# A change to a kernel

A Trainium2 kernel in Tile. Each change is traced through the code before it is run; then its result is given, and at the end why.

## The inputs

From the reference program:

~~~python
D_MODEL = 1024
BATCH = 1
SEQ = 1024
DEPTH = 2
DEC_BATCH = 8
DEC_SEQ = 1
PAST_LEN = 8192
PAGE_SIZE = 128
N_MIXERS = 2
N_LRU = (DEPTH + 1) // 2
N_CMOD = DEPTH // 2
D_RNN = D_MODEL
N_RG_BLOCKS = 4
RG_BLOCK = D_RNN // N_RG_BLOCKS
RG_C = 8.0
LRU_CONV = 4
D_CONV = D_MODEL
CMOD_CONV = 31
D_FF = 3 * D_MODEL
FFN_CONV = 3
N_MEM = 256
XA_HEADS = 4
XA_HEAD_DIM = D_MODEL // XA_HEADS
EPS = 1e-6
kernel_name = "hybrid_rglru_conformer_convffn_step"
_first_inputs = setup_inputs
_narrow_inputs = setup_inputs
~~~

The reference program's inputs, by name, type and shape:

~~~text
x_prompt: float32 [1, 1024, 1024]
x_sample: float32 [8, 1, 1024]
state_lru_h: float32 [1, 8, 1024]
state_lru_conv: float32 [1, 8, 3, 1024]
state_cmod_conv: float32 [1, 8, 30, 1024]
state_ffn_conv: float32 [2, 8, 2, 3072]
cache_mem_k: float32 [2, 8, 256, 4, 256]
cache_mem_v: float32 [2, 8, 256, 4, 256]
mem_prompt: float32 [1, 256, 1024]
norm_mix: float32 [2, 1024]
norm_xa: float32 [2, 1024]
norm_ffn: float32 [2, 1024]
norm_final: float32 [1024]
lru_w_in: float32 [1, 1024, 2048]
lru_conv_w: float32 [1, 4, 1024]
lru_conv_b: float32 [1, 1024]
lru_wa: float32 [1, 4, 256, 256]
lru_ba: float32 [1, 1024]
lru_wx: float32 [1, 4, 256, 256]
lru_bx: float32 [1, 1024]
lru_lambda: float32 [1, 1024]
lru_w_out: float32 [1, 1024, 1024]
cm_w_pw1: float32 [1, 1024, 2048]
cm_b_pw1: float32 [1, 2048]
cm_dw_w: float32 [1, 31, 1024]
cm_dw_b: float32 [1, 1024]
cm_ln_g: float32 [1, 1024]
cm_ln_b: float32 [1, 1024]
cm_w_pw2: float32 [1, 1024, 1024]
mem_norm: float32 [2, 1024]
xa_w_q: float32 [2, 1024, 1024]
xa_w_kv: float32 [2, 1024, 2048]
xa_w_o: float32 [2, 1024, 1024]
ffn_w_up: float32 [2, 1024, 6144]
ffn_conv_w: float32 [2, 3, 3072]
ffn_conv_b: float32 [2, 3072]
ffn_w_down: float32 [2, 3072, 1024]
~~~

## The kernel

This version passes the check below. Parts that the changes do not touch are left out, as marked.

~~~python
from contextlib import ExitStack
import concourse.bass as bass
import concourse.tile as tile
from concourse import mybir
from concourse.masks import make_identity
from concourse._compat import with_exitstack
F32 = mybir.dt.float32
F32R = mybir.dt.float32r
AF = mybir.ActivationFunctionType
ALU = mybir.AluOpType
AX = mybir.AxisListType
PSUM = bass.MemoryType.PSUM
P = 128
D = 1024
KD = 8
NP = 1024
NS = 8
T = NP + NS
CH = 344
NCH = 3
NMEM = 256
# ... lines 22 to 26 left out
GS = 4
# ... lines 28 to 39 left out
WK = (0, 1, 2)
LAST = (0, 392, 776, 1032)
NSLOT = 38
NRAW = 3
NPART = 3
LOOK = 2
# ... lines 46 to 55 left out
):
    nc = tc.nc
    ctx.enter_context(tc.manual_schedule())
    V, S, G, PE = nc.vector, nc.scalar, nc.gpsimd, nc.tensor
# ... lines 60 to 72 left out
    def slot(name, shape=None, dt=F32):
        return sp.tile(shape or [P, T], dt, tag="s", name=nm(name))
# ... lines 75 to 82 left out
    def mmt():
        return banks["pool"].tile([P, NCH, 512], F32, tag="mm", name=nm("mm"))
    def qmt():
        return banks["pool"].tile([P, 2, 512], F32, tag="qm", name=nm("qm"))
    def aux():
        return pa.tile([P, 512], F32, tag="aux", name=nm("aux"))
    def v3(t):
        return t.rearrange("p (c t) -> p c t", c=NCH)
    def act(out, in_, func=AF.Copy, **kw):
        return S.activation(out=out, in_=in_, func=func, **kw)
    def tt(e, out, a, b, op):
        return e.tensor_tensor(out=out, in0=a, in1=b, op=op)
    def stt(out, a, sc, b, op0=ALU.mult, op1=ALU.add, **kw):
        return V.scalar_tensor_tensor(out=out, in0=a, scalar=sc, in1=b, op0=op0, op1=op1, **kw)
# ... lines 97 to 103 left out
    V.tensor_reduce(out=diag, in_=ident.rearrange("p (t c) -> p c t", t=4), axis=AX.X, op=ALU.add)
# ... lines 105 to 112 left out
    first = const([P, 1], "first")
    def part_tiles(name, shape=None):
        return (slot(name + "h", shape, F32R), slot(name + "l", shape, F32R))
    def split(parts, src, scale=None):
        h, l = parts
        if scale is None:
            act(h, src)
            tt(V, l, src, f32(h), ALU.subtract)
        else:
            act(h, src, scale=scale)
            stt(l, src, scale, f32(h), ALU.mult, ALU.subtract)
    def parts_of(name, src, e=None):
# ... lines 125 to 128 left out
    order = []
    def w_cols(key, src, nk=KD, n=P):
# ... lines 131 to 154 left out
        for gi in range(24 // GS):
# ... lines 156 to 167 left out
    wstate = {"cur": 0, "raw": 0, "made": 0, "low": 0, "skew": 0, "eng": V, "lim": len(order)}
    wraw, wmade = [], []
    class W:
        def __init__(self, shape):
            self.n = shape[1] // 2
            half = [shape[0], self.n, *shape[2:]]
            self.h = [wp.tile(half, F32R, tag="wh", name=nm("wh"), bufs=2 * NPART) for _ in range(2)]
            self.l = [wp.tile(half, F32R, tag="wl", name=nm("wl"), bufs=2 * NPART) for _ in range(2)]
# ... lines 176 to 178 left out
    def load_raw(n):
        while wstate["raw"] < min(n, len(order)):
            key, shape, src = order[wstate["raw"]]
            t = wp.tile(shape, F32, tag="w", name=nm("w"), bufs=NRAW)
            nc.sync.dma_start(out=t, in_=src)
            wraw.append(t)
            wstate["raw"] += 1
    def prep(n):
        while wstate["made"] < min(wstate["cur"] + n, wstate["lim"]):
            i = wstate["made"]
            load_raw(i + 1 + RAHEAD)
            w = W(order[i][1])
            for j in range(2):
                act(w.h[j], wraw[i][:, j * w.n:(j + 1) * w.n])
            wmade.append(w)
            wstate["made"] += 1
        prep_low(n)
# ... lines 196 to 203 left out
    def getw(key, look=LOOK):
        i = wstate["cur"]
        assert order[i][0] == key, (order[i][0], key)
        prep(1 + look)
        wstate["cur"] += 1
        return wmade[i]
# ... lines 210 to 215 left out
    def mms(ps, w, xs, ks, chunks, hooks=None, first=0, last=None, passes=(0, 1, 2)):
        last = len(xs) - 1 if last is None else last
# ... lines 218 to 226 left out
    def step(ps, w, xs, hooks=None):
        mms(ps, w, xs, range(len(xs)), range(NCH), hooks)
# ... lines 229 to 231 left out
        for key, n in rows:
# ... lines 233 to 238 left out
    def ca(key, m, i=0, n=1):
        return colA[:, m, offA[key] + i:offA[key] + i + n]
    def cb_(key, m, i=0, n=1):
        return colB[:, m, offB[key] + i:offB[key] + i + n]
# ... lines 243 to 245 left out
    S.dma_start(out=colM, in_=cols_m)
# ... lines 247 to 259 left out
    def mem_stats():
# ... lines 261 to 264 left out
        acc = slot("macc", [P, NMEM])
        V.tensor_reduce(out=acc, in_=sq[0].rearrange("p k t -> p t k"), axis=AX.X, op=ALU.add)
# ... lines 267 to 276 left out
    def kv_start(l, mem):
# ... lines 278 to 281 left out
        def half(hf):
# ... lines 283 to 290 left out
    def kv_cols(kv, cc, hooks=()):
        ps = mmt()
# ... lines 293 to 303 left out
        dst = kv.t[cc // 2]
# ... lines 305 to 328 left out
    def kv_head(l, h):
        raw = slot("kvraw", [P, D])
# ... lines 331 to 333 left out
    def norm_tile(st, m, xm, g):
        if m == 0:
            st["acc"] = slot("acc")
            act(st["acc"], xm, AF.Square)
        else:
            q = slot("sq")
            act(q, xm, AF.Square)
            tt(G, st["acc"], st["acc"], q, ALU.add)
        if g is None:
            return None
        parts = part_tiles("xg")
        split(parts, xm, g)
        return parts
    class Rms:
        def __init__(self, *accs):
            self.accs = accs
            self.t = slot("rstd")
        def part(self, c):
            cols = slice(c * CH, (c + 1) * CH)
            a = aux()
            for i, acc in enumerate(self.accs):
                PE.matmul(a[:, 0:CH], ones_mean, acc[:, cols], start=(i == 0), stop=(i == len(self.accs) - 1))
            act(self.t[:, cols], a[:, 0:CH], AF.Sqrt, bias=eps_t)
            V.reciprocal(out=self.t[:, cols], in_=self.t[:, cols])
    def lead(st, todo, hooks={}):
        r = Rms(st["acc"])
        held = None
        for i, ((key, xs), fin) in enumerate(todo):
            ps = mmt()
            w = getw(key)
            hk = {k: list(v) for k, v in hooks.get(i, {}).items()}
            if i == 1:
                for c in range(NCH):
                    hk.setdefault(WK[c], []).insert(0, lambda c=c: r.part(c))
            step(ps, w, xs, hk)
            if i == 0:
                held = (ps, fin)
                continue
            if i == 1:
                held[1](held[0], r.t)
            fin(ps, r.t)
            pump(2 if i < len(todo) - 1 else 0)
        return r.t
    xd = [x_cols] + [dram([KD, P, T], f"xd{i}") for i in range(1, 5)]
    def spill(i, m, xm):
        S.dma_start(out=xd[i][m], in_=xm)
    def reload(i, m):
        t = slot("x")
        nc.sync.dma_start(out=t, in_=xd[i][m])
        return t
    HT = T // 2
    HC = HT // 2
    def qprod(acc, w, x, first, last):
        n = 2 * len(x[0])
        for k in range(n):
            for i, (wi, xi) in enumerate(PASSES):
                for c in range(2):
                    PE.matmul(
                        acc[:, c, 0:HC], w[wi][:, k, :], x[xi][k // 2][:, k % 2, c * HC:(c + 1) * HC],
                        start=first and k == 0 and i == 0, stop=last and k == n - 1 and i == len(PASSES) - 1,
                        skip_group_check=True)
    def hv(t):
        return t.rearrange("p (c t) -> p c t", c=2)
    class Quarters:
        def __init__(self):
            self.y = {}
            self.t = {}
            self.ops = {n: ([None, None], [None, None]) for n in ("b11", "t1", "t2", "b21", "t3", "b22", "t4")}
        def tile(self, m, xm, g):
            for hf in range(2):
# ... lines 404 to 417 stand in the diff
        def high(self, n, i):
            h, l = self.ops[n]
            h[i], l[i] = part_tiles(n, [P, 2, HT])
            act(h[i], self.src(n, i))
        def low(self, n, i):
# ... lines 423 to 467 stand in the diff
            n = 2 * len(self.pairs)
            for key in ("cur", "made", "low"):
                wstate[key] = self.base + n
            wmade.extend([None] * (self.base + n - len(wmade)))
            wstate["lim"] = len(order) if not limits else limits.pop(0)
    st = {}
    xg = []
    def x_tile(m):
        xg.append(norm_tile(st, m, xt[m], ca("mix", m, 0)))
    ms = []
    kv_cols(kv0, 0, [lambda: (x_load(), ms.append(mem_stats())), x_load, lambda: (x_load(), ms[0]())])
    kv_cols(kv0, 1, [lambda: (x_tile(0), x_load(), x_load()), lambda: (x_tile(1), x_load()),
                     lambda: (x_tile(2), x_load()), x_load])
    load_b()
    kt = kv_kt(kv0)
    kv_cols(kv0, 2, [lambda: x_tile(3), lambda: (x_tile(4), kt[0]()), lambda: (x_tile(5), kt[1]()),
                     lambda: (x_tile(6), kt[2]())])
    kv_cols(kv0, 3, [lambda: (x_tile(7), kt[3]())])
# ... lines 486 to 489 left out
    act(sc_[:, 1, :], sc_[:, 0, :], AF.Exp, scale=-1.0)
    V.tensor_scalar(out=sc_[:, 2, :], in0=sc_[:, 1, :], scalar1=1.0, scalar2=None, op0=ALU.add)
    act(sc_[:, 3, :], sc_[:, 2, :], AF.Ln)
    V.tensor_scalar(out=sc_[:, 4, :], in0=sc_[:, 2, :], scalar1=-1.0, scalar2=None, op0=ALU.add)
    tt(V, sc_[:, 4, :], sc_[:, 1, :], sc_[:, 4, :], ALU.subtract)
    V.reciprocal(out=sc_[:, 5, :], in_=sc_[:, 2, :])
    tt(V, sc_[:, 4, :], sc_[:, 4, :], sc_[:, 5, :], ALU.mult)
    tt(V, sc_[:, 3, :], sc_[:, 3, :], sc_[:, 4, :], ALU.add)
    V.tensor_scalar(out=sc_[:, 5, :], in0=lam, scalar1=-1.0, scalar2=0.0, op0=ALU.mult, op1=ALU.max)
    tt(V, sc_[:, 3, :], sc_[:, 3, :], sc_[:, 5, :], ALU.add)
    V.tensor_scalar(out=c8[:, 0, :], in0=sc_[:, 3, :], scalar1=8.0, scalar2=None, op0=ALU.mult)
    V.tensor_scalar(out=c8[:, 1, :], in0=sc_[:, 3, :], scalar1=-8.0, scalar2=None, op0=ALU.mult)
    lru_s = const([P, KD, NS], "lru_s")
    tmp = slot("tmp", [P, KD, NS, 3])
    tt(V, tmp, colA[:, :, offA["stc"]:offA["stc"] + 24].rearrange("p m (b t) -> p m b t", t=3),
       bc(colA[:, :, offA["cw"]:offA["cw"] + 3], 2, [P, KD, NS, 3]), ALU.mult)
    V.tensor_reduce(out=lru_s, in_=tmp, axis=AX.X, op=ALU.add)
    lstash = const([P, KD, 20], "lstash")
    xl, sgm, yl = {}, {}, {}
    def conv_taps(out, src, taps, n):
        for s_, w in taps:
            stt(out[:, s_:n], src[:, 0:n - s_], w, out[:, s_:n])
    late = []
    def flush():
        while late:
            late.pop(0)()
    def rec_fin(j):
        def fin(ps, rstd, mid=None):
            r = slot("rec")
            tt(V, v3(r), ps[:, :, 0:CH], v3(rstd), ALU.mult)
            if mid:
                mid()
            V.tensor_copy(lstash[:, j, 0:11], r[:, NP - 3:T])
            c = slot("cv")
            V.tensor_scalar(out=c, in0=r, scalar1=ca("cw", j, 3), scalar2=ca("cb", j), op0=ALU.mult, op1=ALU.add)
            conv_taps(c, r, [(1, ca("cw", j, 2)), (2, ca("cw", j, 1)), (3, ca("cw", j, 0))], NP)
            tt(V, c[:, NP:T], c[:, NP:T], lru_s[:, j, :], ALU.add)
            late.append(lambda: xl.update({j: parts_of("xl", c)}))
        return fin
    def gate_hooks(b):
        w = getw(("gates", b), look=0)
        hk = {}
        for n in range(4):
            i, d = n // 2, n % 2
            def unit(i=i, d=d):
                j = 2 * b + d
                ps = mmt()
                step(ps, [lambda k, n=n: w[n](i)[:, k, d * P:(d + 1) * P] for n in range(2)], [xl[2 * b], xl[2 * b + 1]])
# ... lines 538 to 540 left out
            hk[GH[n]] = [unit]
        return hk
    def lru_chain(b):
        js = (2 * b, 2 * b + 1)
        a, a2 = {}, {}
        def one():
            for j in js:
                y = yl[j] = slot("y")
                tt(G, y, f32(xl[j][0]), f32(xl[j][1]), ALU.add)
                tt(G, sgm[(1, j)], sgm[(1, j)], y, ALU.mult)
                a[j] = slot("a")
                th = sgm[(0, j)]
                act(a[j], th, AF.Exp, scale=c8[:, 1, j:j + 1])
                act(th, th, AF.Tanh, scale=c8[:, 0, j:j + 1])
                a2[j] = slot("a2")
                act(a2[j], a[j], AF.Square)
        def two():
            for j in js:
                th = sgm[(0, j)]
                stt(th, a2[j], 1.0, th, ALU.add, ALU.mult)
            for j in js:
                act(sgm[(0, j)], sgm[(0, j)], AF.Sqrt)
        def three():
            for j in js:
                u = sgm[(1, j)]
                tt(V, u, u, sgm[(0, j)], ALU.mult)
            for j in js:
                u, y = sgm[(1, j)], yl[j]
                V.tensor_tensor_scan(out=y[:, 0:NP], data0=a[j][:, 0:NP], data1=u[:, 0:NP], initial=0.0,
                                     op0=ALU.mult, op1=ALU.add)
                tt(V, y[:, NP:T], a[j][:, NP:T], ca("sth", j, 0, NS), ALU.mult)
                tt(V, y[:, NP:T], y[:, NP:T], u[:, NP:T], ALU.add)
                V.tensor_copy(lstash[:, j, 11:20], y[:, NP - 1:T])
        return [one, two, three]
    op = {}
    def gate_fin(j):
        def fin(ps, rstd, mid=None):
            g = slot("gate")
            tt(V, v3(g), ps[:, :, 0:CH], v3(rstd), ALU.mult)
            if mid:
                mid()
            act(g, g, AF.Gelu_apprx_tanh)
            def rest():
                tt(V, g, g, yl[j], ALU.mult)
                op[j] = parts_of("op", g)
            late.append(rest)
        return fin
    wstate["skew"] = 1
    rstd = lead(st, [(("r0", xg), rec_fin(0)), (("r1", xg), rec_fin(1))])
    o = [n for n in LRU_ORDER[2:]]
    pieces = []
    while o:
        n = o.pop(0)
        w = getw(n)
        hk, blk = None, None
        if o and o[0][0] == "g":
            blk = int(o.pop(0)[1])
            hk = gate_hooks(blk)
        if len(pieces) == 1:
            hk = hk or {}
            hk.setdefault(0, []).append(pieces.pop(0))
        ps = mmt()
        step(ps, w, xg, hk)
        prep(1 + LOOK)
        def mid():
            flush()
            if pieces:
                pieces.pop(0)()
            if blk is not None:
                pieces.extend(lru_chain(blk))
# ... lines 611 to 617 stand in the diff
        if pair:
            done = [mmt(), mmt()]
            w = [getw(key + (0,), look=1), getw(key + (1,), look=0)]
            for k in range(KD):
                pair(k)
                if k == PQ:
                    prep(1)
                for n in ((0, 2), (1,)):
# ... lines 626 to 632 stand in the diff
                step(ps, getw(key + (m,)), ops, hooks.get(m))
            xm = xs[m]
            tt(V, v3(xm), ps[:, :, 0:CH], v3(xm), ALU.add)
            if quarters:
                quarters.tile(m, xm, g(m))
                norm_tile(st, m, xm, None)
            else:
                xg.append(norm_tile(st, m, xm, g(m)))
# ... lines 641 to 653 stand in the diff
    def cols_to_rows(stash, n, name):
        r = slot(name, [n, D])
        for g in range(2):
            a = aux()
            for i in range(4):
                PE.transpose(a[0:n, i * P:(i + 1) * P], stash[:, 4 * g + i, :], ident)
            act(r[:, g * 512:(g + 1) * 512], a[0:n, :])
        return r
    def lru_states():
        r = cols_to_rows(lstash, 20, "lrows")
        G.dma_start(out=o_lru_conv_p[0, 0], in_=r[0:3, :])
        G.dma_start(out=o_lru_conv_s[0, :, 2, :], in_=r[3:11, :])
# ... lines 666 to 674 stand in the diff
        osm = small("osm", [P, KD, NS])
        class Head:
            def __init__(self, h):
                self.h = h
                self.raw = kv_head(l, h)
                self.mx, self.p, self.PT, self.x2 = {}, {}, {}, {}
            def KVh(self):
                self.kv = part_tiles("kvp", [P, D])
                act(self.kv[0], self.raw)
            def KVl(self):
                tt(V, self.kv[1], self.raw, f32(self.kv[0]), ALU.subtract)
            def S(self, i):
                a = aux()
                for t in range(2):
                    c0 = (2 * i + t) * P
                    for n, (qi, ki) in enumerate(PASSES):
                        for d in range(2):
                            PE.matmul(a[:, t * 256:(t + 1) * 256], q[2 * self.h + d][qi][:, c0:c0 + P],
# ... lines 693 to 697 left out
                V.tensor_scalar(out=mx[:, 1, :], in0=mx[:, 0, :], scalar1=-ISQ, scalar2=None, op0=ALU.mult)
# ... lines 699 to 701 left out
                for t in range(2):
                    act(p[:, t, :], av[:, t, :], AF.Exp, scale=ISQ, bias=mx[:, 1, t:t + 1],
                        accum_out=mx[:, 2, t:t + 1])
            def N(self, i, e=G):
                mx, p = self.mx.pop(i), self.p[i]
                V.reciprocal(out=mx[:, 3, :], in_=mx[:, 2, :])
                for t in range(2):
                    e.tensor_scalar(out=p[:, t, :], in0=p[:, t, :], scalar1=mx[:, 3, t:t + 1], scalar2=0.0,
                                    op0=ALU.mult, op1=ALU.add)
            def T(self, i):
                if i % 2 == 0:
                    self.PT[i // 2] = part_tiles("PT", [P, 2, 512])
                p = self.p.pop(i)
# ... lines 715 to 721 left out
                tt(V, d[1], av, f32(d[0]), ALU.subtract)
            def Vp(self, dd, hf):
                m = 2 * self.h + dd
                spilled = self.h < 2
                if hf == 0:
                    o[m] = slot("of", [P, NP]) if spilled else part_tiles("o")
                a = aux()
                for mc in range(2):
                    for n, (vi, pi) in enumerate(PASSES):
# ... lines 731 to 733 left out
                if spilled:
                    act(o[m][:, hf * 512:(hf + 1) * 512], a)
                    if hf == 1:
                        S.dma_start(out=od[m], in_=o[m])
                else:
                    d = [x_[:, hf * 512:(hf + 1) * 512] for x_ in o[m]]
                    act(d[0], a)
                    tt(V, d[1], a, f32(d[0]), ALU.subtract)
# ... lines 742 to 813 left out
        def q_fin(m):
            def fin(ps, rstd):
                t = slot("qf")
                tt(V, v3(t), ps[:, :, 0:CH], v3(rstd), ALU.mult)
                q8[m] = small("q8", [P, NS])
                V.tensor_copy(q8[m], t[:, NP:T])
                hi, lo = q[m] = part_tiles("q")
                act(hi, t)
                if m % 2 and m > 1:
                    H[m // 2].KVl()
                tt(V, lo, t, f32(hi), ALU.subtract)
            return fin
        H = {}
# ... lines 827 to 832 left out
        def hooksA(h):
            f = H[h]
            hk = {2: [lambda: f.S(0)], 3: [lambda: f.S(1)], 4: [lambda: f.N(0), lambda: f.S(2)],
                  5: [lambda: f.N(1), lambda: f.T(0), lambda: f.X2k(0)], 6: [lambda: f.S(3), lambda: f.N(2)],
                  7: [lambda: f.T(1), lambda: f.N(3)]}
            if h >= 1:
                e = H[h - 1]
                hk = merge({2: [e.X3]}, hk, {5: [e.X5a]})
            return hk
        def hooksB(h):
            f = H[h]
            hk = {0: [lambda: H.update({h + 1: Head(h + 1)})], 1: [f.X1, lambda: f.X2q(0)], 2: [lambda: f.T(2)],
# ... lines 845 to 848 left out
            if h >= 1:
                e = H[h - 1]
                hk = merge({3: [e.X4]}, hk, {5: [e.X5b], 6: [e.X6]})
# ... lines 852 to 857 left out
        for m in range(KD):
# ... lines 859 to 861 left out
            hk = {}
            if h >= 0:
                pk = {PK[m % 2]: [lambda: prep(LOOK)]}
                hk = merge(hooksA(h), pk) if m % 2 == 0 else merge(pk, hooksB(h))
            if m == 1:
                hk = {3: [lambda: H.update({0: Head(0)})], 7: [lambda: H[0].KVh(), lambda: H[0].KVl()]}
                hk = merge({WK[c]: [lambda c=c: r.part(c)] for c in range(NCH)}, hk)
# ... lines 869 to 876 left out
        raws = [slot("oraw") for m in range(4)]
# ... lines 878 to 882 left out
        def o_lo(m):
            h, lo = o[m]
# ... lines 885 to 891 left out
        ps0 = mmt()
        w0 = getw(("o", l, 0), look=0)
        ops = [o.get(m) for m in range(KD)]
        e.Vp(1, 1)
        run(ps0, w0, 4)
        ps1 = mmt()
        w1 = getw(("o", l, 1), look=0)
        run(ps1, w1, 4)
        f.X1()
        o_hi(0)
        f.S(0)
# ... lines 903 to 908 left out
        run(ps0, w0, 5)
        o_hi(1)
        f.S(1)
        o_lo(1)
        run(ps1, w1, 5)
        f.N(0, V)
        e.X3()
        o_hi(2)
        f.S(2)
        o_lo(2)
        f.N(1, V)
        run(ps0, w0, 0)
        f.T(0)
        run(ps1, w1, 0)
        f.S(3)
        run(ps0, w0, 1)
        f.N(2, V)
        f.T(1)
        o_hi(3)
        run(ps1, w1, 1)
# ... lines 929 to 932 left out
        run(ps0, w0, 2)
        f.N(3, V)
        f.T(2)
        f.X2b(0, 1)
        f.Vp(1, 0)
        run(ps1, w1, 2)
        f.T(3)
# ... lines 940 to 942 left out
        run(ps0, w0, 3)
        f.Vp(0, 1)
        f.X3()
        run(ps1, w1, 3)
        e.X6()
        f.Vp(1, 1)
        prep(LOOK - 1)
        ops = [o[m] for m in range(KD)]
        run(ps0, w0, 6)
        f.X4()
        run(ps1, w1, 6)
        run(ps0, w0, 7)
        f.X5b()
        run(ps1, w1, 7)
        f.X6()
        for m in range(KD):
            d = [x_[:, NP:T] for x_ in o[m]]
            V.tensor_copy(d[0], osm[:, m, :])
# ... lines 961 to 967 stand in the diff
    def ffn_states_load():
        sin["F"] = slot("colF", [P, KD, 96])
        nc.sync.dma_start(out=sin["F"], in_=cols_f)
    def ffn_states_in():
        colF = sin["F"]
        for l in range(2):
            prod = slot("prod", [P, KD, NS, 3])
            for t in range(2):
                s = colF[:, :, l * 48:(l + 1) * 48].rearrange("p m (b t h) -> p m b t h", t=2, h=3)[:, :, :, t, :]
                w = colB[:, :, offB["fw"] + l * 9 + t * 3:offB["fw"] + l * 9 + t * 3 + 3]
                d = ffn_s[:, l] if t == 0 else prod
                tt(V, d, s, bc(w, 2, [P, KD, NS, 3]), ALU.mult)
# ... lines 980 to 1098 stand in the diff
                last_down(l, a, x)
                return
            for m in range(KD):
                ps = mmt()
                if m % 2 == 0:
# ... lines 1104 to 1123 stand in the diff
        return nst, nxg, x
    def last_down(l, a, x):
        w = []
        prep_low(len(order))
        for m2 in range(4):
            i = wstate["cur"]
            wstate["cur"] += 1
            if i < len(wmade):
                w.append(wmade[i])
                continue
            load_raw(i + 1)
            wd = part_tiles("wd", [P, GS, 256])
            split(wd, wraw[i])
            parts = [lambda k, t=t: t[:, k, :] for t in wd]
            w.append(parts)
            wmade.append(parts)
            wstate["made"] += 1
            wstate["low"] += 1
        turn = [0]
        def bank():
            turn[0] += 1
            return aux() if turn[0] % 2 else mmt()[:, 0, :]
        def norm(r, n, acc, xs, gs):
            rs = slot("rs", [P, n])
            def stats():
                sm = bank()
                PE.matmul(sm[:, 0:n], ones_mean, acc, start=True, stop=True)
                act(rs, sm[:, 0:n], AF.Sqrt, bias=eps_t)
            def out(m):
                xm = xs[m]
                tt(G if m in gs else V, xm, xm, rs, ALU.mult)
                (nc.sync, S)[m % 2].dma_start(out=y_cols[m, :, r], in_=xm)
            return [stats, lambda: V.reciprocal(out=rs, in_=rs)] + [lambda m=m: out(m) for m in range(KD)]
        todo = []
        for c in range(NCH):
            r = slice(LAST[c], LAST[c + 1])
            n = LAST[c + 1] - LAST[c]
            acc = slot("acc", [P, n])
            q = None
            xs = []
            def part(ps, m, ks):
                for k in ks:
                    for i, (wi, xi) in enumerate(PASSES):
                        PE.matmul(ps[:, 0:n], w[m // 2][wi](k)[:, (m % 2) * P:(m % 2 + 1) * P], a[k][xi][:, r],
                                  start=(k == 0 and i == 0), stop=(k == GS - 1 and i == len(PASSES) - 1))
            begun = []
            if c == 0:
                for m in range(2):
                    begun.append(bank())
                    part(begun[m], m, range(GS - 1))
            for m in range(KD):
                if m < len(begun):
                    ps = begun[m]
                    part(ps, m, (GS - 1,))
                else:
                    ps = bank()
                    part(ps, m, range(GS))
                xm = slot("xc", [P, n])
                xs.append(xm)
                tt(V, xm, ps[:, 0:n], x[m][:, r], ALU.add)
                if q is not None:
                    tt(V, acc, acc, q, ALU.add)
                    q = None
                if m == 0:
                    act(acc, xm, AF.Square)
                else:
                    q = slot("sq", [P, n])
                    act(q, xm, AF.Square)
                    if m == KD - 1:
                        tt(V, acc, acc, q, ALU.add)
                act(xm, xm, scale=cb_("fin", m))
# ... lines 1195 to 1199 left out
    def ffn_states_out(l, ths=range(3)):
        for th in ths:
            r = slot("frows", [10, D])
            for g in range(2):
                a = aux()
                for i in range(4):
                    PE.transpose(a[0:10, i * P:(i + 1) * P], fstash[:, th * KD + 4 * g + i, :], ident)
                act(r[:, g * 512:(g + 1) * 512], a[0:10, :])
            G.dma_start(out=o_ffn_p[l, 0, :, th * D:(th + 1) * D], in_=r[0:2, :])
            G.dma_start(out=o_ffn_s[l, :, 1, th * D:(th + 1) * D], in_=r[2:10, :])
            if th == 2:
                G.dma_start(out=o_ffn_s[l, :, 0, :], in_=state_ffn_conv[l, :, 1, :])
    cm_s = const([P, KD, NS], "cm_s")
    tapc = const([P, KD - NVT, 32], "tapc")
    G.dma_start(out=tapc, in_=taps_[:, NVT:])
# ... lines 1215 to 1223 left out
        V.tensor_reduce(out=cm_s[:, :, hf * 4:(hf + 1) * 4], in_=pc, axis=AX.X, op=ALU.add)
    st, xg = attention(0, st, xg, lambda m: cb_("ffn", m, 0), 1, 2,
                       {2: {0: [ffn_states_load], 4: [lru_states]}, 3: {4: [ffn_states_in]}})
    st, xg, _ = ffn(0, st, xg, lambda m: ca("mix", m, 1), 2, 3,
# ... lines 1228 to 1235 left out
        def start():
            act(cc[j], g, AF.Identity, scale=cb_("dw", j, 30), bias=cb_("dwb", j))
            tt(V, cc[j][:, NP:T], cc[j][:, NP:T], cm_s[:, j, :], ALU.add)
# ... lines 1239 to 1256 left out
    def taps_in(j):
        tap_x[j] = []
        for g in range(4):
            tap_x[j].append(slot("tx"))
            b = gd[j][32 * g:32 * g + 32, :]
            src = bass.AP(b.tensor, b.offset + 21, [[1, 4], [32 + NP, 32], [1, T]])
            G.dma_start(out=tap_x[j][g], in_=src)
    def taps(j, c):
# ... lines 1265 to 1267 left out
        for q in range(8):
            lo = max(0, 4 * q - 8) if c == 0 else 0
# ... lines 1270 to 1279 left out
    def b_fin(j):
        def fin(ps, rstd):
            sg = sgs[j] = slot("sg")
            tt(V, v3(sg), ps[:, :, 0:CH], v3(rstd), ALU.mult)
            act(sg, sg, AF.Sigmoid, bias=cb_("cmb", j, 1))
            dve_work(DW[0])
        return fin
    def a_fin(j):
        def fin(ps, rstd):
            g = slot("glu")
            tt(V, v3(g), ps[:, :, 0:CH], v3(rstd), ALU.mult)
            stt(g, g, cb_("cmb", j, 0), sgs.pop(j), ALU.add, ALU.mult)
            V.tensor_copy(cstash[:, j, :], g[:, NP - 30:T])
            if j < NVT:
                chain(j, g)
            else:
                taps_out(j, g)
            dve_work(DW[0])
# ... lines 1298 to 1309 left out
        G.dma_start(out=o_cm_p[0, 0], in_=r[0:30, :])
        G.dma_start(out=o_cm_s[0, :, 29, :], in_=r[30:38, :])
        G.dma_start(out=o_cm_s[0, :, 0:29, :], in_=state_cmod_conv[0, :, 1:30, :])
# ... lines 1313 to 1388 left out
    st, xg = out_proj(("pw2",), z, lambda m: cb_("xa", m, 1), 3, 4, pair=lambda k: z_step(k + 4))
    cm_states_out()
    st, xg = attention(1, st, xg, lambda m: cb_("ffn", m, 1), 4, 1)
# ... lines 1392 to 1436 left out
def kernel(**inputs):
# ... lines 1438 to 1442 left out
    for name, a in _lay_out(inputs).items():
        arrays[f"in_{name}_dram"] = a
        args.append(nc.dram_tensor(f"in_{name}_dram", a.shape, mybir.dt.from_np(a.dtype), kind="ExternalInput").ap())
    for i, shape in enumerate(_OUTS):
        args.append(nc.dram_tensor(f"out_{i}_dram", shape, F32, kind="ExternalOutput").ap())
# ... lines 1448 to 1451 left out
~~~

## The check

Each version is built for the chip and then run in the instruction-level simulator with its race detector on. The run must end, and the outputs must be finite and agree with the reference within bounds. A version can fail by a data race, a semaphore race, a deadlock, NaN or inf, wrong values, a read of memory that it has not written, or a refusal by the build. The simulator fills memory that was never written with NaN and refuses most reads of bytes that still belong to an earlier tile. Tile gives a tile its slot at its first write; tiles of one tag take their slots in the order in which the code first writes them, while other ready work may be reordered; a deadlock over slots is found when the kernel is built.

## Change 1, to the kernel above

~~~diff
--- before.py
+++ after.py
@@ -404,14 +404,14 @@
                 if m % 2 == 0:
                     self.y[(m // 2, hf)] = slot("y", [P, 2, HT])
                 act(self.y[(m // 2, hf)][:, m % 2, :], xm[:, hf * HT:(hf + 1) * HT], scale=g)
-        def sum(self, n, i, e):
+        def sum(self, n, i):
             y, t = self.y, self.t
-            a, b = {"t1": (y.get((i, 1)), y.get((i, 0))),
-                    "t2": (y.get((i + 2, 1)), t.get(("t1", i))),
-                    "t3": (y.get((i + 2, 1)), y.get((i, 1))),
-                    "t4": (y.get((i + 2, 0)), t.get(("t2", i)))}[n]
-            t[(n, i)] = slot(n, [P, 2, HT])
-            tt(e, t[(n, i)], a, b, ALU.subtract)
+            a, b, into = {"t1": (y.get((i, 1)), y.get((i, 0)), None),
+                          "t2": (y.get((i + 2, 1)), t.get(("t1", i)), t.get(("t1", i))),
+                          "t3": (y.get((i + 2, 1)), y.get((i, 1)), y.get((i, 1))),
+                          "t4": (y.get((i + 2, 0)), t.get(("t2", i)), y.get((i + 2, 0)))}[n]
+            t[(n, i)] = slot(n, [P, 2, HT]) if into is None else into
+            tt(V, t[(n, i)], a, b, ALU.subtract)
         def src(self, n, i):
             where = {"b11": (i, 0), "b21": (i + 2, 0), "b22": (i + 2, 1)}
             return self.y[where[n]] if n in where else self.t[(n, i)]
@@ -423,45 +423,68 @@
             h, l = self.ops[n]
             tt(V, l[i], self.src(n, i), f32(h[i]), ALU.subtract)
         def split(self, n, i):
+            if n[0] == "t":
+                self.sum(n, i)
             self.high(n, i)
             self.low(n, i)
-    QP = (("a", "b11"), ("c", "t1"), ("b", "t2"), ("a", "b21"), ("b", "t3"), ("c", "b22"), ("b", "t4"))
-    NQ = len(QP)
+    QP = {"P1": ("a", "b11", True, False), "P6": ("b", "t2", True, False), "P2": ("a", "b21", False, True),
+          "P7": ("b", "t3", False, False), "P5": ("c", "t1", True, False), "P4": ("b", "t4", False, True),
+          "P3": ("c", "b22", False, True)}
+    QFIRST = ((0, "P1"), (0, "P5"), (1, "P1"), (0, "P2"), (1, "P2"), (0, "P6"), (1, "P6"), (0, "P7"), (1, "P7"),
+              (0, "P4"), (0, "P3"), (1, "P4"), (1, "P5"), (2, "P1"), (1, "P3"))
+    def qsequence(npair):
+        return list(QFIRST) + [(p, n) for p in range(2, npair) for n in QP if (p, n) != (2, "P1")]
     class QWeights:
-        def __init__(self, pairs):
-            self.base = wstate["cur"]
-            for p, (k0, k1) in enumerate(pairs):
-                assert (order[self.base + 2 * p][0], order[self.base + 2 * p + 1][0]) == (k0, k1)
-            self.pairs = pairs
-            self.sums = {}
-            self.made = {}
-        def raws(self, p):
-            load_raw(self.base + 2 * p + 2)
-            a, b = wraw[self.base + 2 * p:self.base + 2 * p + 2]
-            return a[:, 0:4, :], a[:, 4:8, :], b[:, 0:4, :], b[:, 4:8, :]
+        SUM = {"P5": 1, "P6": 2, "P7": 3, "P3": 4}
+        def __init__(self, pairs, seq):
+            self.pairs, self.seq = pairs, seq
+            self.sums, self.made, self.slots = {}, {}, {}
+        def start(self, base):
+            self.base = base
+            for p, (k0, k1) in enumerate(self.pairs):
+                assert (order[base + 2 * p][0], order[base + 2 * p + 1][0]) == (k0, k1)
+            self.left = {base + 2 * p + i: 7 - 2 * i for p in range(len(self.pairs)) for i in range(2)}
+            self.done = base
+        def fetch(self):
+            while self.left.get(self.done) == 0:
+                self.done += 1
+            load_raw(min(self.done + NRAW, self.base + 2 * len(self.pairs)))
+        def raw(self, p, i, half):
+            n = self.base + 2 * p + i
+            load_raw(n + 1)
+            self.left[n] -= 1
+            assert self.left[n] >= 0
+            return wraw[n][:, 4 * half:4 * half + 4, :]
         def sum(self, p, n):
-            if p >= len(self.pairs):
+            if (p, n) in self.sums or p >= len(self.pairs):
                 return
-            a11, a12, a21, a22 = self.raws(p)
-            if n % 2 == 1:
-                t = slot("ws", [P, 2, 4, P])
-                self.sums[(p, n)], self.sums[(p, n + 1)] = t[:, 0], t[:, 1]
-            a, b, op = {1: (a21, a22, ALU.add), 2: (self.sums.get((p, 1)), a11, ALU.subtract),
-                        3: (a11, a21, ALU.subtract), 4: (a12, self.sums.get((p, 2)), ALU.subtract)}[n]
-            tt(G, self.sums[(p, n)], a, b, op)
+            half = (p, n > 2)
+            if half not in self.slots:
+                self.slots[half] = slot("ws", [P, 2, 4, P])
+            t = self.slots[half][:, (n - 1) % 2]
+            op = ALU.subtract
+            if n == 1:
+                a, b, op = self.raw(p, 1, 0), self.raw(p, 1, 1), ALU.add
+            elif n == 2:
+                a, b = self.sums[(p, 1)], self.raw(p, 0, 0)
+            elif n == 3:
+                a, b = self.raw(p, 0, 0), self.raw(p, 1, 0)
+            else:
+                a, b = self.raw(p, 0, 1), self.sums[(p, 2)]
+            self.sums[(p, n)] = t
+            tt(V, t, a, b, op)
         def src(self, n):
-            p, j = divmod(n, NQ)
-            a11, a12, a21, a22 = self.raws(p)
-            if j in (0, 3, 6):
-                return (a11, a12, a22)[j // 3]
-            return self.sums[(p, {1: 1, 2: 2, 4: 3, 5: 4}[j])]
+            p, name = self.seq[n]
+            if name in self.SUM:
+                return self.sums[(p, self.SUM[name])]
+            return self.raw(p, *{"P1": (0, 0), "P2": (0, 1), "P4": (1, 1)}[name])
         def high(self, n):
-            if n < NQ * len(self.pairs):
+            if n < len(self.seq):
                 w = self.made[n] = (wp.tile([P, 4, P], F32R, tag="wh", name=nm("wh"), bufs=2 * NPART),
                                     wp.tile([P, 4, P], F32R, tag="wl", name=nm("wl"), bufs=2 * NPART))
                 act(w[0], self.src(n))
         def low(self, n):
-            if n < NQ * len(self.pairs):
+            if n < len(self.seq):
                 w = self.made[n]
                 tt(V, w[1], self.src(n), f32(w[0]), ALU.subtract)
         def close(self):
@@ -611,7 +634,7 @@
                 pieces.pop(0)()
         (rec_fin if n[0] == "r" else gate_fin)(int(n[1]))(ps, rstd, mid)
     flush()
-    def out_proj(key, ops, g, src, dst, done=(), hooks={}, pair=None, quarters=None):
+    def out_proj(key, ops, g, src, dst, done=(), hooks={}, pair=None, quarters=None, qw=None):
         st = {}
         xg = []
         xs = [reload(src, 0), reload(src, 1)]
@@ -626,7 +649,7 @@
                     for m in range(2):
                         mms(done[m], w[m], ops, [k], range(NCH), last=KD - 1 if n == (1,) else KD, passes=n)
         for m in range(KD):
-            if m < len(done):
+            if m < len(done) and done[m] is not None:
                 ps = done[m]
             else:
                 ps = mmt()
@@ -641,13 +664,26 @@
             spill(dst, m, xm)
             if m + 2 < KD:
                 xs.append(reload(src, m + 2))
-            if quarters and m in (3, 4, 5, 6):
-                i = (m - 3) % 2
-                if m < 5:
-                    quarters.split("b11", i)
-                    quarters.sum("t1", i, G)
-                else:
-                    quarters.split("t1", i)
+            if quarters and m in (1, 3):
+                quarters.split("b11", m // 2)
+            if quarters and m in (2, 4):
+                quarters.split("t1", m // 2 - 1)
+            if quarters and m == 5:
+                qw.fetch()
+            if quarters and m == 6:
+                late = mmt()
+                step(late, getw(key + (7,)), ops, hooks.get(7))
+                done = [None] * 7 + [late]
+                for n in range(4):
+                    if n == 1:
+                        qw.sum(0, 1)
+                    qw.high(n)
+                    qw.low(n)
+                for n in range(2, 5):
+                    qw.sum(0, n)
+                qw.fetch()
+                quarters.split("b21", 0)
+                quarters.split("t2", 0)
         return st, quarters or xg
     wstate["skew"] = 0
     st, xg = out_proj(("lout",), [op[j] for j in range(8)], lambda m: cb_("xa", m, 0), 0, 1)
@@ -666,9 +702,12 @@
         G.dma_start(out=o_lru_h_p[0], in_=r[11:12, :])
         G.dma_start(out=o_lru_h_s[0], in_=r[12:20, :])
         G.dma_start(out=o_lru_conv_s[0, :, 0:2, :], in_=state_lru_conv[0, :, 1:3, :])
+    up_w = [QWeights([(("up", l, t), ("up", l, 24 + t)) for t in range(24)], qsequence(24)) for l in range(2)]
     pm = const([P, 2, NS, 32], "pm")
     G.memset(pm, 0.0)
     def attention(l, st, xg, g_next, src, dst, hooks=None):
+        qw = up_w[l]
+        qw.start(wstate["cur"] + 2 * KD)
         qd = dram([NS, NH, HD], f"qd{l}")
         od = dram([4, P, NP], f"od{l}")
         q, q8, o = {}, {}, {}
@@ -961,7 +1000,7 @@
             tt(V, d[1], osm[:, m, :], f32(d[0]), ALU.subtract)
         mms(ps0, w0, ops, range(KD), (2,))
         mms(ps1, w1, ops, range(KD), (2,))
-        return out_proj(("o", l), ops, g_next, src, dst, [ps0, ps1], hooks or {}, quarters=Quarters())
+        return out_proj(("o", l), ops, g_next, src, dst, [ps0, ps1], hooks or {}, quarters=Quarters(), qw=qw)
     fstash = const([P, 24, 10], "fstash")
     ffn_s = const([P, 2, KD, NS, 3], "ffn_s")
     sin = {}
@@ -980,119 +1019,110 @@
             tt(V, ffn_s[:, l], ffn_s[:, l], prod, ALU.add)
     ad = [dram([24, P, T], f"ad{l}") for l in range(2)]
     def ffn(l, st, q, g_next, src, dst, hooks={}):
-        npair = 24
-        qw = QWeights([(("up", l, t), ("up", l, 24 + t)) for t in range(npair)])
+        npair, ngrp = 24, 24 // GS
+        qw, seq = up_w[l], qsequence(24)
         use_banks("qm")
-        acc, es, gs, us, cs = {}, {}, {}, {}, {}
-        r = []
+        acc, es, gs, us, cs, left = {}, {}, {}, {}, {}, {}
         lo, hi = slice(0, HT), slice(HT, T)
         def qv(t):
             return t[:, :, 0:HC]
         def taps_of(p):
             return [cb_("fw", p % KD, l * 9 + tap * 3 + p // KD) for tap in range(3)]
-        def evac(p, s):
-            A = acc
-            if s == 0:
-                es[p] = slot("e", [P, 2, HT])
-                act(hv(es[p][:, 0, :]), qv(A["a"]))
-            elif s == 1:
-                act(hv(es[p][:, 1, :]), qv(A["c"]))
-            elif s == 2:
+        def evac(p, n):
+            ps = qv(acc[(p, QP[n][0])])
+            if n == "P1":
+                es[p] = slot("e", [P, HT])
+                act(hv(es[p]), ps)
+            elif n == "P6":
                 gs[p] = slot("g")
-                tt(V, hv(gs[p][:, hi]), qv(A["b"]), hv(es[p][:, 0, :]), ALU.add)
-            elif s == 3:
-                tt(V, hv(gs[p][:, lo]), qv(A["a"]), hv(r[0].t[:, lo]), ALU.mult)
-            elif s == 4:
+                tt(V, hv(gs[p][:, hi]), ps, hv(es[p]), ALU.add)
+            elif n == "P2":
+                if p not in gs:
+                    gs[p] = slot("g")
+                act(hv(gs[p][:, lo]), ps)
+            elif n == "P7":
                 us[p] = slot("u")
-                tt(V, hv(us[p][:, hi]), qv(A["b"]), hv(es[p][:, 0, :]), ALU.add)
-                tt(G, us[p][:, hi], us[p][:, hi], es[p][:, 1, :], ALU.add)
-            elif s == 5:
-                tt(V, hv(gs[p][:, hi]), qv(A["c"]), hv(gs[p][:, hi]), ALU.add)
-            elif s == 6:
-                tt(G, gs[p][:, hi], gs[p][:, hi], r[0].t[:, hi], ALU.mult)
-                tt(V, hv(us[p][:, lo]), qv(A["b"]), hv(es.pop(p)[:, 0, :]), ALU.add)
-        def conv(p, s):
-            if p < 0 or p >= npair:
-                return
-            th, jj = p // KD, p % KD
-            if s == 1:
-                G.tensor_copy(fstash[:, p, :], gs[p][:, NP - 2:T])
-                cs[p] = slot("c")
-                act(cs[p], gs[p], AF.Identity, scale=taps_of(p)[2], bias=cb_("fb", jj, l * 3 + th))
-            elif s == 2:
-                conv_taps(cs[p], gs[p], [(1, taps_of(p)[1])], NP)
-            elif s == 3:
-                conv_taps(cs[p], gs.pop(p), [(2, taps_of(p)[0])], NP)
-                tt(V, cs[p][:, NP:T], cs[p][:, NP:T], ffn_s[:, l, jj, :, th], ALU.add)
-                act(cs[p], cs[p], AF.Gelu_apprx_tanh)
-            elif s == 5:
-                tt(G, cs[p], cs[p], r[0].t, ALU.mult)
-            elif s == 7:
-                tt(V, cs[p], cs[p], us.pop(p), ALU.mult)
-            elif s == 9:
-                S.dma_start(out=ad[l][p], in_=cs.pop(p))
-        first = {0: [lambda: [q.split("t2", i) for i in range(2)]],
-                 1: [lambda: [q.split("b21", i) for i in range(2)]],
-                 2: [lambda: [q.split("t3", i) for i in range(2)]],
-                 3: [lambda: [q.split("b22", i) for i in range(2)]],
-                 4: [lambda: [q.split("t4", i) for i in range(2)]]}
-        for n in range(5):
-            if n in (1, 2, 4, 5):
-                qw.sum(0, {1: 1, 2: 2, 4: 3, 5: 4}[n])
-            qw.high(n)
-            if n < 4:
-                qw.low(n)
-        for i in range(2):
-            q.sum("t2", i, V)
-            q.sum("t4", i, G)
-            q.sum("t3", i, G)
-        qw.sum(0, 4)
-        for f in first[0]:
-            f()
-        x, raw, parts = [], {}, {}
+                tt(V, hv(us[p][:, hi]), ps, hv(es[p]), ALU.add)
+                if p in left:
+                    left.pop(p)()
+            elif n == "P5":
+                def fin():
+                    tt(V, hv(us[p][:, hi]), ps, hv(us[p][:, hi]), ALU.add)
+                if p in us:
+                    fin()
+                else:
+                    left[p] = fin
+            elif n == "P4":
+                tt(V, hv(us[p][:, lo]), ps, hv(es.pop(p)), ALU.add)
+            elif n == "P3":
+                tt(V, hv(gs[p][:, hi]), ps, hv(gs[p][:, hi]), ALU.add)
+        whole = {p: i for i, (p, n) in enumerate(seq) if n == "P3"}
+        def conv(i):
+            for p in range(npair):
+                th, jj, k = p // KD, p % KD, i - whole[p]
+                if k == 1:
+                    tt(V, gs[p], gs[p], r.t, ALU.mult)
+                elif k == 2:
+                    G.tensor_copy(fstash[:, p, :], gs[p][:, NP - 2:T])
+                    cs[p] = slot("c")
+                    act(cs[p], gs[p], AF.Identity, scale=taps_of(p)[2], bias=cb_("fb", jj, l * 3 + th))
+                elif k == 3:
+                    conv_taps(cs[p], gs[p], [(1, taps_of(p)[1])], NP)
+                elif k == 4:
+                    conv_taps(cs[p], gs.pop(p), [(2, taps_of(p)[0])], NP)
+                    tt(V, cs[p][:, NP:T], cs[p][:, NP:T], ffn_s[:, l, jj, :, th], ALU.add)
+                    act(cs[p], cs[p], AF.Gelu_apprx_tanh)
+                elif k == 6:
+                    tt(V, us[p], us[p], cs.pop(p), ALU.mult)
+                elif k == 7 and p >= npair - GS:
+                    tt(V, us[p], us[p], r.t, ALU.mult)
+                elif k == 8:
+                    S.dma_start(out=ad[l][p], in_=us.pop(p))
+        beside = {0: [("b21", 1), ("t2", 1)], 1: [("t3", 0)], 2: [("t3", 1)], 3: [("t4", 0)], 4: [("t4", 1)],
+                  5: [("b22", 0)], 6: [("b22", 1)]}
+        x, z, raw, parts = [], [], {}, {}
         def a_load(t):
             raw[t] = slot("ar")
             nc.sync.dma_start(out=raw[t], in_=ad[l][t])
         def a_parts(t):
             parts[t] = parts_of("act", raw.pop(t))
-        for p in range(npair):
-            for s in range(NQ):
-                N = NQ * p + s
-                where, moving = QP[s]
-                if s < 3:
-                    acc[where] = qmt()
-                qprod(acc[where], qw.made.pop(N), q.ops[moving], s < 3, s in (3, 5, 6))
-                if p == 0 and s == 2:
-                    r.append(Rms(st["acc"]))
-                    for c in range(NCH):
-                        r[0].part(c)
-                qw.high(N + 5)
-                qw.low(N + 4)
+        wsums = {0: [(1, 1), (1, 2)], 2: [(1, 3)], 4: [(1, 4)], 9: [(2, 1), (2, 2)], 11: [(2, 3)], 13: [(2, 4)]}
+        for i, (p, n) in enumerate(seq):
+            if p > 1 and i > 14 and n in ("P2", "P7", "P5"):
+                wsums[i] = {"P2": [(p + 1, 1), (p + 1, 2)], "P7": [(p + 1, 3)], "P5": [(p + 1, 4)]}[n]
+        r = Rms(st["acc"])
+        end = len(seq) - len(QP)
+        qw.high(4)
+        for i, (p, n) in enumerate(seq):
+            where, moving, first, last = QP[n]
+            if first:
+                acc[(p, where)] = qmt()
+            qprod(acc[(p, where)], qw.made.pop(i), q.ops[moving], first, last)
+            if i in (8, 9, 10):
+                r.part(i - 8)
+            qw.high(i + 5)
+            qw.low(i + 4)
+            s = i - end
+            if s == 0:
+                qw.close()
+                a_load(0)
+                a_load(1)
+            elif s > 0:
                 if s in (1, 2, 4, 5):
-                    qw.sum(p + 1, {1: 1, 2: 2, 4: 3, 5: 4}[s])
-                conv(p - 1, s)
-                conv(p - 2, s + 7)
-                evac(p, s)
-                if p == 0 and s + 1 in first:
-                    for f in first[s + 1]:
-                        f()
-                if p == npair - 1:
-                    if s == 1:
-                        qw.close()
-                        a_load(0)
-                        a_load(1)
-                    elif s >= 2:
-                        if s < 4:
-                            a_load(s)
-                        if s < 6:
-                            a_parts(s - 2)
-                        if s > 4:
-                            prep(s - 4)
+                    a_parts({1: 0, 2: 1, 4: 2, 5: 3}[s])
+                if s in (2, 3):
+                    a_load(s)
+                if s > 3:
+                    prep(s - 3)
+            conv(i)
+            evac(p, n)
+            for k in wsums.get(i, ()):
+                qw.sum(*k)
+            qw.fetch()
+            for f in beside.get(i, ()):
+                q.split(*f)
         use_banks("mm")
-        for m in range(KD):
-            x.append(reload(src, m))
         nst, nxg = {}, []
-        ngrp = 24 // GS
         for gi in range(ngrp):
             a = [parts.pop(t) for t in range(gi * GS, gi * GS + GS)]
             if gi == ngrp - 1 and g_next is None:
@@ -1104,20 +1134,29 @@
                     w = getw(("dn", l, gi, m // 2))
                 c0 = (m % 2) * P
                 hk = hooks.get(m) if gi == ngrp - 1 else None
-                if 1 < gi < 5 and m == 4:
-                    hk = {2: [lambda: ffn_states_out(l, [gi - 2])]}
+                if 0 < gi < 4 and m == 4:
+                    hk = {2: [lambda: ffn_states_out(l, [gi - 1])]}
                 step(ps, [lambda k, f=w[n]: f(k)[:, c0:c0 + P] for n in range(2)], a, hk)
-                if gi == 0:
-                    conv(npair - 1, m)
-                    conv(npair - 2, m + 7)
-                elif gi == 1:
-                    conv(npair - 1, m + 8)
+                conv(len(seq) + gi * KD + m)
                 if gi + 1 < ngrp:
                     if m < GS:
                         a_load((gi + 1) * GS + m)
                     if 1 <= m <= GS:
                         a_parts((gi + 1) * GS + m - 1)
-                tt(V, v3(x[m]), ps[:, :, 0:CH], v3(x[m]), ALU.add)
+                if gi == 0:
+                    z.append(slot("z"))
+                    act(v3(z[m]), ps[:, :, 0:CH])
+                    continue
+                if gi == ngrp - 2:
+                    x.append(reload(src, m))
+                d = z if gi < ngrp - 1 else x
+                tt(V, v3(d[m]), ps[:, :, 0:CH], v3(d[m]), ALU.add)
+                if gi == ngrp - 2:
+                    tt(G, z[m], z[m], r.t, ALU.mult)
+                    if m > 0:
+                        tt(V, x[m - 1], x[m - 1], z[m - 1], ALU.add)
+                    if m == KD - 1:
+                        tt(V, x[m], x[m], z[m], ALU.add)
                 if gi == ngrp - 1:
                     nxg.append(norm_tile(nst, m, x[m], g_next(m)))
                     spill(dst, m, x[m])
~~~

### Trace

1. Hunks in order.
- `Quarters.sum` writes t2, t3 and t4 over t1, y(i,1) and y(i+2,0) (tag "s").
- `Quarters.split` now computes the sum first.
- `QP`, `QFIRST` and `qsequence` set a new product order, interleaved over pairs 0 to 2.
- `QWeights` gains `left` and `fetch` for raw tiles (tag "w", 3 slots), with its sums on V in "ws" slots.
- `out_proj` runs the m=7 product early and starts the first four products' weights.
- `attention` calls `qw.start`.
- `ffn` has accumulators keyed by (p, bank name), new `evac` and `conv`, `beside` and `wsums` tables, and a `z` sum scaled once by `r.t`.

2. In-place sums. Does t2 destroy t1 before t1 is split? t1(0) and t1(1) are split, high and low, at m=2 and m=4. t2(0) comes at m=6 and t2(1) at i=0. t3 overwrites y(i,1), whose only other reader is t1. t4(0) overwrites y(2,0) at i=3; b21(0) was split at m=6. t4(1) at i=4 follows b21(1), split at i=0. `b22` reads y(i+2,1), which nothing overwrites. These are in order.

3. Moving operands against products. The sequence is i0 (0,P1), i1 (0,P5), i2 (1,P1), i3 (0,P2), i4 (1,P2), i5 (0,P6), i6 (1,P6), i7 (0,P7), i8 (1,P7), i9 (0,P4), i10 (0,P3), i11 (1,P4), i12 (1,P5), i13 (2,P1), i14 (1,P3). b21 is complete after i0 and read at i3. t2 is complete after i0 and read at i5; t3 after i2, read at i7; t4 after i4, read at i9; b22 after i6, read at i10. Each is written first.

4. Raw weight counts, 7 and 5. On the first raw of a pair, P1 reads twice (high, low), P2 twice, and sums 2, 3 and 4 once each: 7. On the second, sum 1 reads twice, sum 3 once and P4 twice: 5. `assert self.left[n] >= 0` holds. At m=6 raw 0 reaches zero and raw 3 loads. At i4 raw 2 reaches zero, at i5 raw 1, so raws 4 and 5 load, before `high(13)` at i8 reads raw 4. In the steady part (4,P1), index 28, is made high at i=23; raw 8 was fetched at i=15. The three slots suffice.

5. Weight sums before their `high`. `high(6)` at i1 needs (1,2), written at i0. `high(8)` at i3 needs (1,3), written at i2. `high(15)` at i10 needs (2,2), written at i9. Middle trip: (4,P6), index 29, is made at i=24 from (4,2), written at i=23. At p=23 the requests for pair 24 return at once.

6. PSUM. The Strassen order needs P5 read before P3 adds to bank "c". For p=0 the read is deferred through `left` to the P7 evacuation at i7, and P3 is at i10. For p=1 it is read at i12, P3 at i14. Live `qm` tiles at i6 are (0,c), (0,b) and (1,b), since (1,a) ended at i4. That makes three tiles of two banks. The constructor of the pool is left out; slots come from a free pool, so three is enough if that is its size.

7. "s" slots, limit 38. At i8: 28 operand parts, `acc`, `rstd`, 2 ws, 2 e, 2 g and 2 u give 38. It fits, because the (0,P3) ws slot was released by `low(10)` at i6. A steady trip peaks at 29 + 8 = 37. In `out_proj` at m=6: 16 attention parts, 6 y tiles (y(0,0) and y(1,0) are done), 2 t1, 8 parts, acc, 2 x and one sq give 36. No cycle shows from the printed lines.

8. Evacuation of g. Who writes both halves of `gs[p]` under one name? For p>=2 the order is P6, then P2. P6 runs `gs[p] = slot("g")` and writes `hi`; P2 sees `p in gs` and writes `lo` by `act(hv(gs[p][:, lo]), ps)`. Both halves land in one tile.

9. The same for p=0. At i3 the product is (0,P2): `if p not in gs` is true, so a tile g_A is created and its `lo`, columns 0 to 515, is written. At i5 the product is (0,P6). Its branch has no such guard: `gs[p] = slot("g")` runs unconditionally and puts a new tile g_B in `gs[0]`. The next line writes only `gs[p][:, hi]`, columns 516 to 1031. At i10 P3 again updates only `hi`. No later line writes `lo` of g_B. For p=1 the same occurs at i4 and i6.

10. First reader. At i=11, `k = i - whole[0] = 1`, so `tt(V, gs[p], gs[p], r.t, ALU.mult)` reads all 1032 columns of g_B. Columns 0 to 515 have no write in that tile. The "s" slots have been reused many times by then, so those bytes belong to an earlier tile. Could g_B alias g_A legitimately? Each is a separate `slot` call, so g_A's contents confer no written bytes on g_B. The read is of foreign or unwritten bytes on every schedule.

11. Remaining places. `r.part` runs at i8 to i10, before the i=11 reader. The deferred row factor is sound: z sums groups 0 to 4 without r and is multiplied by r at gi=4, while pairs 20 to 23 take r at k=7. For p=23 the spill falls at i=175, gi=0, m=7, before its load at gi=4. `fstash` of p=23 is written at i=169, before `ffn_states_out` at gi=3. `late = mmt()` is local to `out_proj`, and m=7 reuses it through `done[7]`. Whether `wstate["cur"] + 2 * KD` meets the up weights depends on the left-out order lines; an assert guards it.

12. Weighing. The tight places (slots, raw counts, PSUM tiles) come out within bounds. The certain fault is P6 replacing the g tile that P2 had already half filled for pairs 0 and 1 in layer 0's feed-forward. The forecast is that the build completes and the simulator refuses the multiply at i=11, because half of its input tile was never written and its slot last held another tile.

Verdict before the run: it reads memory that it has not written, or goes out of bounds (chance of passing: 3 in 100).

### Result

The version read memory that it had not written, or went out of bounds.

~~~text
RuntimeError: Attempt to read data for sbuf tensor g_884_6207 (id: 762) accessed memory that's potentially conflicting with
  - y_784_5475 (line 74, id: 672)
~~~

## Trying a fix

Steps 9 and 10 found this fault. The reader's tile g_884_6207 (id 762) fits the second g tile from the P6 branch; y_784_5475 (id 672, line 74) is the earlier tile whose bytes its unwritten columns still hold. P6 needs P2's guard.

~~~diff
--- before.py
+++ after.py
@@ -1035,5 +1035,6 @@
                 act(hv(es[p]), ps)
             elif n == "P6":
-                gs[p] = slot("g")
+                if p not in gs:
+                    gs[p] = slot("g")
                 tt(V, hv(gs[p][:, hi]), ps, hv(es[p]), ALU.add)
             elif n == "P2":
~~~

Whichever of P2 and P6 comes first now makes the tile and the other fills its remaining half, so columns 0 to 1031 are written before i=11. The tile of i3 or i4 lives on where a second one was taken, so the live count after i6 stays 28 + 7 and the later peak recounts to 38 of 38. The remaining risk is a value or memory fault later in the feed-forward that the stop hid. Chance of passing: 83 in 100.

The patched version passed the check.

The run confirms that one guard in P6 closes the refused read and that nothing further stops the check; the patched version was not run on a chip. The patch cures the fault: the `lo` columns that P2 writes for pairs 0 and 1 now stay in the tile that is read. It adds no ordering edge by hand and gives up no part of the change. No other printed branch shows the same slip.

## Why change 1 failed

The rule, that most reads of bytes that still belong to an earlier tile are refused, comes from the check; the missing write comes from the code. Before the change every pair took one fixed order, and the single `gs[p] = slot("g")` stood in the first branch to write `gs[p]`, so no guard was needed. On a chip (not run) the code shows the harm: the P2 product of pairs 0 and 1 is dropped, and stale bytes enter the multiply, the convolution and the output.

The trace in hindsight. The forecast before the first run was right, by the real cause. Step 9 decided it, and step 10 found the reader, which recounts, since `whole[0]` is 10.

Step 7 is false where it says the tiles at i8 "give 38". `low(12)` at i8 is the last reader of pair 1's first ws slot and stands before `evac` writes `us[1]`. One ws slot then remains, giving 28 + 1 + 1 + 1 + 2 + 2 + 2 = 37. The steady count of 37 is also one too high: `conv` reads `gs[p - 1]` for the last time before `evac` writes `us[p]`, so at most 7 tiles stand beside the 29, which makes 36. The trace missed the full point at i17, where the opening meets the steady order: 28 parts, `rstd`, 2 ws, `gs[1]`, `gs[2]`, `us[0]` to `us[2]`, `cs[1]` and `es[2]` make 38, which just fits.

Step 6 rested on the left-out pool size and step 11 on left-out order lines; the patched version, which shares both and passed, settles them for the check.

To carry over. When a change reorders products so that either of two branches may come first, check that the shared tile is allocated only once, by a guard in both branches or by an allocation before either, and run the special opening sequence by hand as well as the steady one.
